# A change to a kernel

A Trainium2 kernel in raw Bass. Each change is traced through the code before it is run; then its result is given, and at the end why.

## The inputs

From the reference program:

~~~python
D_MODEL = 1024
BATCH = 1
SEQ = 512
DEPTH = 2
CHUNK = 64
N_A_LAYERS = DEPTH // 2
N_B_LAYERS = DEPTH - N_A_LAYERS
A_WIDTH = 2 * D_MODEL
A_GROUP_LEN = 128
A_HEAD_CH = 128
A_HEADS = A_WIDTH // A_HEAD_CH
B_HEAD_DIM = 64
B_HEADS = D_MODEL // B_HEAD_DIM
B_WIDTH = B_HEADS * B_HEAD_DIM
B_PREV_CHUNKS = 8
B_BAND = (B_PREV_CHUNKS + 1) * CHUNK
B_LEFT_PAD = B_PREV_CHUNKS * CHUNK
REL_CLIP = 256
N_REL = 2 * REL_CLIP + 1
EPS = 1e-6
NEG_INF = -1e30
DEPTH_2 = 1
HG_HEADS = 8
HG_DIM = 128
HG_WIDTH = HG_HEADS * HG_DIM
HG_CHUNK = 32
MLA_HEADS = 8
QK_NOPE = 128
QK_ROPE = 64
QK_DIM = QK_NOPE + QK_ROPE
V_DIM = 128
Q_LORA = 3 * D_MODEL // 8
KV_LORA = D_MODEL // 4
MLA_WIDTH = MLA_HEADS * V_DIM
Q_BLOCK = 128
ROPE_THETA = 10000.0
N_BRANCH = 2
IN_SPLITS = (HG_WIDTH, HG_WIDTH, HG_WIDTH, HG_WIDTH,
             Q_LORA, KV_LORA, QK_ROPE, MLA_WIDTH,
             N_BRANCH * D_MODEL)
IN_COLS = sum(IN_SPLITS)
_drawn_inputs = setup_inputs
def setup_inputs(seed=0):
    out = dict(first_inputs(seed))
    for name, value in second_inputs(seed + 1).items():
        if name != "x":
            out[name + "_2"] = value
    return out
def setup_inputs(seed=0):
    import zlib
    import numpy as np
    out = dict(_drawn_inputs(seed))
    spreads = {}
    factors = {'a_norm_g': 3.305,
     'a_ln_g': 8.0,
     'a_ln_b': 8.0,
     'kv_norm_g': 8.0,
     'b_norm_g': 8.0,
     'final_norm_g': 2.71,
     'norm_g_2': 5.962,
     'b_gate_2': 8.0,
     'lb_logits_2': 8.0,
     'hg_norm_g_2': 28.646,
     'q_a_g_2': 8.0,
     'kv_a_g_2': 8.0,
     'final_norm_g_2': 7.745}
    for name, (base, spread) in spreads.items():
        noise = np.random.default_rng([zlib.crc32(name.encode()), seed]).standard_normal(out[name].shape)
        drawn = base * np.exp(spread * noise) if base else spread * noise
        out[name] = __import__('jax').numpy.asarray(drawn.astype(out[name].dtype))
    for name, factor in factors.items():
        out[name] = (out[name] * factor).astype(out[name].dtype)
    return out
~~~

## The kernel

This version passes the check below. Parts that the changes do not touch are left out, as marked.

~~~python
from contextlib import ExitStack
import numpy as np
import concourse.bass as bass
from concourse import mybir
F32 = mybir.dt.float32
F32R = mybir.dt.float32r
U32 = mybir.dt.uint32
ALU = mybir.AluOpType
ACT = mybir.ActivationFunctionType
P = 128
S = 512
D = 1024
KT = D // P
TT = S // P
AW = 2048
AH = AW // P
BH, BD = 16, 64
# ... lines 18 to 25 left out
MH = 8
QL, KL = 3, 2
DN_BANK = (1, 0, 2, 5, 4)
W2B = (0, 1, 3, 2)
NOPE, ROPE = 128, 64
EPS = 1e-6
NEG = -1e30
SLAB = 1024
LOOKAHEAD = 3
def slab_order():
    order = [("v", n) for n in range(16)] + [("uz", n) for n in range(32)] + [("w1", n) for n in range(16)]
# ... lines 37 to 39 left out
    for h in range(HH):
        order += [("hq", h), ("hf", h)] + ([("mz", h - 1)] if h >= 1 else [])
        order += ([("hv", TT + n) for n in range(TT)] if h == 0 else []) + [("hz", h)]
    order += [("dn", 0), ("dn", 1), ("mz", HH - 1), ("dn", 2), ("dn", 3), ("dn", 4), ("dn", 5)]
    order += [("g0", 0), ("pa", 0)]
    for h in range(MH - 1):
        order += [("qk", h), ("g0", h + 1)] + ([("uv", h // 2)] if h % 2 == 0 else []) + [("pa", h + 1)]
# ... lines 47 to 53 stand in the diff
KEPT = [("w3", m) for m in range(KT // 2)]
RING = {slab: n for n, slab in enumerate(slab for slab in ORDER if slab not in KEPT)}
# ... lines 56 to 61 stand in the diff
        return (QL * (2 - i % 2) + KL) * P
    return KL * 2 * P if name == "uv" else SLAB
# ... lines 64 to 78 stand in the diff
KW = [S - P * k for k in range(TT)]
KO = [sum(KW[:k]) for k in range(TT)]
AB = (2 * S, 5 * S + 2 * P)
AK = ((0, S, 2 * S, S + KW[1]), (2 * P + S, 2 * P, 0, 2 * P + KW[1]))
AO = [(0, 2)] * (PAIRS - 1) + [(7, 2)]
AQ = [[AK[q][TT - 1 - t] for t in range(TT)] for q in range(2)]
class Steps:
    def __init__(self, sem, names, rounds=1, prime=0):
        self.sem, self.names, self.rounds, self.prime = sem, list(names), rounds, prime
        self.n, self.next = len(self.names), 0
        assert len(set(self.names)) == self.n
    def did(self, name):
        assert self.names[self.next % self.n] == name, (name, self.names[self.next % self.n])
        self.next += 1
        return self.sem
    def at(self, name, r=0):
# ... lines 95 to 101 stand in the diff
            return where.enter_context(nc.sbuf_tensor(name, shape, dt))
        def sem(name):
            return ctx.enter_context(nc.semaphore(name))
        vec = sb("vec", [P, NVEC], F32)
        cst = sb("cst", [P, 2 * P + 1], F32)
        ident, ones, eps = cst[:, 0:P], cst[:, P:2 * P], cst[:, 2 * P:2 * P + 1]
# ... lines 108 to 111 left out
        whi = sb("whi", [P, 4, SLAB], F32R)
        wlo = sb("wlo", [P, 4, SLAB], F32R)
        hhi = sb("hhi", [P, KT, S], F32R)
        hlo = sb("hlo", [P, KT, S], F32R)
        with ExitStack() as scope:
            x0 = sb("x0", [P, KT, S], F32, scope)
            mzg = sb("mzg", [P, KT, S], F32, scope)
        yhi = sb("yhi", [P, AH, S], F32R)
# ... lines 120 to 124 left out
        ylo = sb("ylo", [P, AH, S], F32R)
        rtok = sb("rtok", [P, 3, TT], F32)
        rt1 = sb("rt1", [P, 3, TT], F32)
        rt2 = sb("rt2", [P, 8, TT], F32)
        rt3 = sb("rt3", [P, 3, 2, TT], F32)
        g12 = sb("g12", [P, KT], F32)
        with ExitStack() as scope:
            x = sb("x", [P, KT, S], F32, scope)
            nsq = sb("nsq", [P, 2, S], F32, scope)
            nacc = sb("nacc", [P, S], F32, scope)
            nr = sb("nr", [P, 2, S], F32, scope)
            adiag = nr[:, 1, :]
            nfull = sb("nfull", [P, 3, S], F32, scope)
            bb = sb("bb", [P, AH, P], F32, scope)
            wt_all = sb("wt_all", [P, AH, P], F32, scope)
        with ExitStack() as scope:
# ... lines 141 to 143 left out
            diag = sb("diag", [P, 2, S], F32, scope)
# ... lines 145 to 202 left out
        with ExitStack() as scope:
            lhi = sb("lhi", [P, QL + KL, S], F32R, scope)
            llo = sb("llo", [P, QL + KL, S], F32R, scope)
            mcg = sb("mcg", [P, 2, S], F32, scope)
# ... lines 207 to 213 left out
            with ExitStack() as part:
# ... lines 215 to 220 left out
                mph = sb("mph", [P, SW], F32R, part)
                mpl = sb("mpl", [P, SW], F32R, part)
                msm = sb("msm", [P, 4, TT], F32, part)
# ... lines 224 to 230 stand in the diff
        bank = [banks[:, i * S:(i + 1) * S] for i in range(8)]
        raw_loaded = [sem("raw_loaded0"), sem("raw_loaded1")]
        hi_done = sem("hi_done")
        lo_done = sem("lo_done")
# ... lines 235 to 241 stand in the diff
        def steps(name, names, rounds=1, prime=0):
            s = Steps(sem(name), names, rounds, prime)
            all_steps.append(s)
            return s
        def numbered(name, n):
            return [f"{name}{i}" for i in range(n)]
# ... lines 248 to 256 left out
        nbP = steps("nb_pe", ["tok", "wide"])
        nbA = steps("nb_act", ["root"] + numbered("hi", 2 * KT))
        nbV = steps("nb_dve", ["mean", "inv", "diag", "full0"]
                    + [name for k in range(1, 2 * KT) for name in (f"full{k}", f"lo{k - 1}")] + [f"lo{2 * KT - 1}"])
        n2P = steps("n2_pe", ["tok", "wide"])
# ... lines 262 to 269 stand in the diff
        vaV = steps("va_dve", ["mask", "aggr", "eps", "inv", "shift"])
        uzP = steps("uz_pe", ["mix0", "mix1", "turn0", "turn1"], 8, prime=1)
        uzA = steps("uz_act", ["vhi", "whi", "u0", "u1", "mixed0", "mixed1", "z0", "z1"], 8, prime=1)
        uzV = steps("uz_dve", ["norm", "vlo", "wlo"] + [f"{n}{q}" for q in range(2)
                    for n in ("affine", "gate", "y", "yhi", "ylo")], 8, prime=1)
# ... lines 275 to 320 left out
        mtP = steps("mt_pe", ["t", "o"], MH)
        mtA = steps("mt_act", ["phi"], MH)
        mtV = steps("mt_dve", ["plo", "y", "yhi", "ylo"], MH)
        mcA = steps("mc_act", ["gate"], KT)
        mcV = steps("mc_dve", ["part"], KT)
# ... lines 326 to 341 stand in the diff
                    eng.sem_inc(s.sem, s.prime * s.n)
        def col(name, i=0):
# ... lines 344 to 346 left out
        def parts(slab):
            if slab in RING:
# ... lines 349 to 354 stand in the diff
            def table(q, head):
                rows = rel_tab[head, :, :]
                sp.dma_start(tab[:, q, 0:S - BD], rows[:, 0:S - BD]).then_inc(ld_tab[q], 16)
                sp.dma_start(tab[BD:P, q, S - BD:S], rows[BD:P, S - BD:S]).then_inc(ld_tab[q], 16)
            for n in range(NSLAB):
                width = slab_width(n)
                if n < TT:
                    sp.dma_start(x0[:, 2 * n:2 * n + 2, :], xt[:, 2 * n:2 * n + 2, :]).then_inc(ld_x[n], 16)
                for q in range(2):
                    if n == AT["av", 2]:
                        sp.wait_ge(st_rel, 16)
                        sp.wait_ge(atM.sem, atM.all())
                        table(q, q)
                    for i in range(PAIRS - 1):
                        if n == AT["az", i] + 7:
                            sp.wait_ge(asV.sem, asV.at(f"max{q}", i))
                            table(q, 2 * i + 2 + q)
                for m in range(KT):
                    if n == AT["pa", m] + 7:
                        sp.wait_ge(mcV.sem, mcV.at("part", m))
                        sp.dma_start(tk[m, :, :], mcg[:, m % 2, :]).then_inc(st_t[m % 2], 16)
                    if m < 2 and n == AT["qk", MH - 1] + 6 + m:
                        sp.wait_ge(slab_used, AT["qk", MH - 1] + 1)
                        sp.wait_ge(st_t[m % 2], 16 * (KT // 2))
                        sp.dma_start(mgt[:, m % 2, :], tk[m, :, :]).then_inc(ld_t[m % 2], 16)
                    if m >= 2 and RING.get(LOADS[n]) == RING["pb", m - 2] + 5:
                        sp.wait_ge(mgV.sem, mgV.at("sum", m - 2))
                        sp.dma_start(mgt[:, m % 2, :], tk[m, :, :]).then_inc(ld_t[m % 2], 16)
# ... lines 383 to 393 stand in the diff
                width = slab_width(n)
                pool.wait_ge(hi_done, n + 1)
                hi, lo = parts(LOADS[n])
                nc.gpsimd.tensor_tensor(lo[:, 0:width], raw[:, n % 2, 0:width], f32(hi[:, 0:width]),
                                        ALU.subtract).then_inc(lo_done, 1)
        @block.tensor
        def _(pe):
            prime(pe, [uzP])
            def mm3(dst, a, b, first, last):
                nc.tensor.matmul(dst, a[0], b[0], start=first, stop=False)
                nc.tensor.matmul(dst, a[1], b[0], start=False, stop=False)
                return nc.tensor.matmul(dst, a[0], b[1], start=False, stop=last)
            def slab(name, i, dst, rhs, first=True, last=True, between=None, tiles=None, offset=0, heads=None,
                     ks=range(KT)):
# ... lines 408 to 413 left out
                        pe.wait_ge(heads.sem, heads.at("ylo", k))
# ... lines 415 to 430 left out
            def mean_squares():
                pe.wait_ge(proV.sem, proV.at(f"acc{KT - 1}"))
                pe.wait_ge(proV.sem, proV.at("bb"))
                for t in range(TT):
                    tok = nc.tensor.matmul(bank[4][:, t:t + 1], acc0[:, t * P:(t + 1) * P], ones[:, 0:1], start=True,
# ... lines 436 to 447 left out
                        pe.wait_ge(proV.sem, proV.at("mean"))
                        pe.wait_ge(n0[2].sem, n0[2].at("mean"))
# ... lines 450 to 460 left out
            for i in range(0, 8):
# ... lines 462 to 470 left out
                pe.wait_ge(uzV.sem, uzV.at("wlo", i))
                for q in range(2):
                    pe.wait_ge(uzA.sem, uzA.at(f"mixed{q}", i - 1))
                    cols = slice(q * P, (q + 1) * P)
# ... lines 475 to 505 left out
                            pe.wait_ge(w1V.sem, w1V.at("lo", k))
# ... lines 507 to 519 left out
                            pe.wait_ge(w1V.sem, w1V.at("acc", KT - 1))
# ... lines 521 to 525 left out
                            pe.wait_ge(nbV.sem, nbV.at("diag"))
                            nc.tensor.matmul(bank[3], ones, adiag, start=True, stop=True).then_inc(nbP.did("wide"), 1)
# ... lines 528 to 575 left out
            pe.wait_ge(auV.sem, auV.at("ylo", PAIRS - 2))
# ... lines 577 to 609 left out
                        pe.wait_ge(n2V.sem, n2V.at("diag"))
                        nc.tensor.matmul(bank[3], ones, diag[:, 0, :], start=True, stop=True).then_inc(n2P.did("wide"), 1)
# ... lines 612 to 630 left out
                        pe.wait_ge(htV.sem, htV.at("diag", s - 1))
# ... lines 632 to 648 left out
                pe.wait_ge(hoA.sem, hoA.at("sq", u))
# ... lines 650 to 748 left out
                    pe.wait_ge(mcV.sem, mcV.at("part", r))
# ... lines 750 to 763 left out
            def ml_attended(s):
                pe.wait_ge(mtV.sem, mtV.at("plo", s))
                pe.wait_ge(mvV.sem, mvV.at("lo1", s // 2))
                cols = slice((s % 2) * P, (s % 2 + 1) * P)
# ... lines 768 to 771 left out
            def ml_values(p):
# ... lines 773 to 776 left out
                for t in range(TT):
                    cols = slice(t * P, (t + 1) * P)
# ... lines 779 to 783 left out
            def ml_scores(r):
                pe.wait_ge(mpV.sem, mpV.at("klo", r))
                pe.wait_ge(mrV.sem, mrV.at("lo1", r // 2))
                for t, (b, c) in enumerate([(5, QW[2]), (6, 0), (5, 0), (4, 0)]):
                    cols, keys, to = slice(t * P, (t + 1) * P), slice(0, QW[t]), bank[b][:, c:c + QW[t]]
# ... lines 789 to 794 left out
            for g, t in enumerate((0, QL)):
                for b in range(TT):
                    tok = nc.tensor.matmul(bank[6][:, g * TT + b:g * TT + b + 1], dsq[:, t, b * P:(b + 1) * P], ones[:, 0:1],
# ... lines 798 to 801 left out
            pe.wait_ge(dnV.sem, dnV.at("diag"))
            for g, b in enumerate((6, 3)):
                wide = nc.tensor.matmul(bank[b], ones, ddiag[:, g, :], start=True, stop=True)
# ... lines 805 to 808 left out
            for r in range(MH):
# ... lines 810 to 820 left out
                if r == 0:
                    pe.wait_ge(mcV.sem, mcV.at("part", 0))
                if r >= 1:
                    if r >= 2:
                        pe.wait_ge(mtV.sem, mtV.at("y", r - 2))
# ... lines 826 to 832 left out
                    slab("g1", 1, bank[2], h)
            ml_turned(MH - 1)
            pe.wait_ge(mgA.sem, mgA.at("gate", 0))
# ... lines 836 to 899 stand in the diff
            act.dma_start(cst[:, :], consts).then_inc(ld_vec, 16)
            prime(act, [uzA])
            cuts = iter(range(NSLAB))
            def cut():
                n = next(cuts, None)
                if n is None:
                    return
                width = slab_width(n)
                act.wait_ge(raw_loaded[n % 2], 16 * (n // 2 + 1))
                slab = LOADS[n]
                if slab in KEPT:
                    act.wait_ge(slab_used, AT["pa", KT - 1] + 1)
                elif RING[slab] >= 4:
                    act.wait_ge(slab_used, AT[FREED[RING[slab] - 4]] + 1)
                nc.scalar.activation(parts(slab)[0][:, 0:width], raw[:, n % 2, 0:width], ACT.Copy).then_inc(hi_done, 1)
            def used(name, i):
                act.wait_ge(slab_used, AT[name, i] + 1)
            act.wait_ge(ld_vec, 32)
            for j in range(TT):
                cut()
                act.wait_ge(ld_x[j], 16)
                for t in (2 * j, 2 * j + 1):
                    nc.scalar.activation(yhi[:, KT + t, :], x0[:, t, :], ACT.Copy,
                                         scale=col("a_g", t)).then_inc(proA.did(f"hi{t}"), 1)
# ... lines 924 to 933 left out
            act.wait_ge(proV.sem, proV.at("inv"))
            nc.scalar.activation(rtok[:, 2, :], rtok[:, 1, :], ACT.Sqrt).then_inc(proA.did("tok"), 1)
            act.wait_ge(n0[2].sem, n0[2].at("inv"))
            nc.scalar.activation(r0[:, 0, :], r0[:, 1, :], ACT.Sqrt).then_inc(n0[1].did("root"), 1)
            act.wait_ge(proA.sem, proA.at("tok"))
            for r in range(4):
# ... lines 940 to 947 left out
                for t in range(TT):
                    nc.scalar.activation(vraw[:, t, r * S:(r + 1) * S], bank[4 * (r % 2) + t], ACT.Gelu_apprx_tanh,
                                         scale=rtok[:, 2, t:t + 1]).then_inc(vA.did(f"gelu{t}"), 1)
# ... lines 951 to 956 left out
            act.wait_ge(vaV.sem, vaV.at("inv"))
# ... lines 958 to 969 left out
                act.wait_ge(uzV.sem, uzV.at("wlo", i))
# ... lines 971 to 990 left out
                    act.wait_ge(w1V.sem, w1V.at("acc", m - 2))
# ... lines 992 to 1037 left out
            act.wait_ge(nbV.sem, nbV.at("inv"))
# ... lines 1039 to 1103 left out
                    act.wait_ge(hoV.sem, hoV.at("ylo", u - 1))
# ... lines 1105 to 1217 left out
            act.wait_ge(dnV.sem, dnV.at("inv"))
# ... lines 1219 to 1229 left out
                    act.wait_ge(mgV.sem, mgV.at("lo", m - 2))
# ... lines 1231 to 1240 left out
            act.wait_ge(dnP.sem, dnP.at("wide"))
# ... lines 1242 to 1248 left out
            for r in range(MH):
# ... lines 1250 to 1259 left out
                if even:
                    act.wait_ge(mrV.sem, mrV.at("sum", p))
                    for q in range(2):
                        rows = slice(ROPE * q, ROPE * (q + 1))
# ... lines 1264 to 1270 left out
                if even:
                    used("uv", p)
                    if r >= 1:
                        act.wait_ge(mtP.sem, mtP.at("o", r - 1))
                    for b in range(2):
                        nc.scalar.activation(mv2[:, 0, 2 * b:2 * b + 2, :], bank[b].rearrange("p (t v) -> p t v", t=2),
                                             ACT.Copy).then_inc(mvA.did(f"hi{b}"), 1)
                    cut()
                act.wait_ge(msV.sem, msV.at("neg", r))
                for t in range(TT):
                    row = msc[:, QO[t]:QO[t] + QW[t]]
                    e = nc.scalar.activation(row, row, ACT.Exp, bias=msm[:, 1, t:t + 1], accum_out=msm[:, 2, t:t + 1])
                e.then_inc(msA.did("exp"), 1)
            gate1(1)
            cut()
            ml_probabilities(MH - 1)
# ... lines 1287 to 1292 stand in the diff
                if m + 2 < KT:
                    gate1(m + 2)
                cut()
# ... lines 1296 to 1317 stand in the diff
            prime(dve, [uzV])
            def used(name, i):
                dve.wait_ge(slab_used, AT[name, i] + 1)
            def add_square(v, t, name="acc"):
                if t == 0:
                    V.tensor_copy(nacc[:, :], nsq[:, 0, :]).then_inc(v.did(f"{name}0"), 1)
                else:
                    dve.wait_ge(v.sem, v.at(f"{name}{t - 1}"))
                    V.tensor_tensor(nacc[:, :], nacc[:, :], nsq[:, t % 2, :], ALU.add).then_inc(v.did(f"{name}{t}"), 1)
            def cols(name, n, first=0):
                return [vec[:, VEC[name] + first + t:VEC[name] + first + t + 1] for t in range(n)]
# ... lines 1329 to 1351 left out
            for n in range(AH):
                last = V.scalar_tensor_tensor(bb[:, n, :], bank[4 + n // 4][:, (n % 4) * P:(n % 4 + 1) * P],
                                              cols("ln_b", 1, n)[0], bb[:, n, :], ALU.mult, ALU.add)
            last.then_inc(proV.did("bb"), 1)
            dve.wait_ge(proP.sem, proP.at("tok"))
            V.tensor_scalar(rtok[:, 0, :], bank[4][:, 0:TT], 1.0 / D, EPS, ALU.mult, ALU.add).then_inc(proV.did("mean"), 1)
            dve.wait_ge(proV.sem, proV.at("mean"))
            V.reciprocal(rtok[:, 1, :], rtok[:, 0, :]).then_inc(proV.did("inv"), 1)
            dve.wait_ge(proP.sem, proP.at("ms"))
            V.tensor_scalar(r0[:, 0, :], bank[5], 1.0 / D, EPS, ALU.mult, ALU.add).then_inc(n0[2].did("mean"), 1)
            dve.wait_ge(n0[2].sem, n0[2].at("mean"))
# ... lines 1363 to 1368 left out
            V.tensor_tensor(lb[:, 2, :], lb[:, 1, :], lb[:, 0, :], ALU.mult).then_inc(proV.did("low"), 1)
            dve.wait_ge(proV.sem, proV.at("low"))
            V.tensor_scalar(lb[:, 3, :], lb[:, 2, :], -1.0, 1.0, ALU.mult, ALU.add).then_inc(proV.did("high"), 1)
# ... lines 1372 to 1376 left out
            dve.wait_ge(n0[1].sem, n0[1].at("root"))
# ... lines 1378 to 1400 left out
            dve.wait_ge(vaA.sem, vaA.at("root"))
# ... lines 1402 to 1414 left out
                dve.wait_ge(uzA.sem, uzA.at("whi", i))
                V.tensor_tensor(wtlo[:, :, :], wt[:, :, :], f32(wthi[:, :, :]), ALU.subtract).then_inc(uzV.did("wlo"), 1)
# ... lines 1417 to 1443 left out
                dve.wait_ge(w1A.sem, w1A.at("sq", m))
                if m == 0:
                    V.tensor_copy(nacc[:, :], nsq[:, 0, :]).then_inc(w1V.did("acc"), 1)
                else:
                    dve.wait_ge(w1V.sem, w1V.at("acc", m - 1))
                    V.tensor_tensor(nacc[:, :], nacc[:, :], nsq[:, m % 2, :], ALU.add).then_inc(w1V.did("acc"), 1)
                dve.wait_ge(w1A.sem, w1A.at("hi", m))
                V.scalar_tensor_tensor(hlo[:, m, :], x[:, m, :], cols("kv_g", KT)[m], f32(hhi[:, m, :]), ALU.mult,
                                       ALU.subtract).then_inc(w1V.did("lo"), 1)
            dve.wait_ge(nbP.sem, nbP.at("tok"))
            V.tensor_scalar(rt1[:, 0, :], bank[1][:, 0:TT], 1.0 / D, EPS, ALU.mult, ALU.add).then_inc(nbV.did("mean"), 1)
            dve.wait_ge(nbV.sem, nbV.at("mean"))
            V.reciprocal(rt1[:, 1, :], rt1[:, 0, :]).then_inc(nbV.did("inv"), 1)
            dve.wait_ge(nbA.sem, nbA.at("root"))
            V.tensor_tensor(adiag.rearrange("p (t n) -> p t n", n=P), ident.unsqueeze(1).to_broadcast([P, TT, P]),
                            rt1[:, 2, :].unsqueeze(2).to_broadcast([P, TT, P]), ALU.mult).then_inc(nbV.did("diag"), 1)
            dve.wait_ge(nbP.sem, nbP.at("wide"))
# ... lines 1461 to 1504 left out
                V.tensor_copy(hhi[:, i, :], ay[:, :]).then_inc(auV.did("yhi"), 1)
                dve.wait_ge(auV.sem, auV.at("yhi", i))
                V.tensor_tensor(hlo[:, i, :], ay[:, :], f32(hhi[:, i, :]), ALU.subtract).then_inc(auV.did("ylo"), 1)
# ... lines 1508 to 1546 left out
            V.tensor_tensor(g12[:, :], vec[:, VEC["fin1"]:VEC["fin1"] + KT], vec[:, VEC["n2_g"]:VEC["n2_g"] + KT],
                            ALU.mult).then_inc(w2V.did("gain"), 1)
# ... lines 1549 to 1555 left out
                    dve.wait_ge(w2A.sem, w2A.at(("sq" if name == "acc" else "sqg") + str(m)))
# ... lines 1557 to 1561 left out
            dve.wait_ge(n2P.sem, n2P.at("tok"))
            V.tensor_scalar(rt2[:, 0, :], bank[0][:, 0:TT], 1.0 / D, EPS, ALU.mult, ALU.add).then_inc(n2V.did("mean"), 1)
            dve.wait_ge(n2V.sem, n2V.at("mean"))
            V.reciprocal(rt2[:, 5, :], rt2[:, 0, :]).then_inc(n2V.did("inv"), 1)
            dve.wait_ge(n2V.sem, n2V.at("inv"))
            V.scalar_tensor_tensor(rt2[:, 1, :], bank[0][:, TT:2 * TT], 1.0 / D, rt2[:, 5, :], ALU.mult,
                                   ALU.mult).then_inc(n2V.did("part"), 1)
            dve.wait_ge(n2V.sem, n2V.at("part"))
# ... lines 1570 to 1574 left out
            dve.wait_ge(n2A.sem, n2A.at("root"))
            V.tensor_tensor(diag[:, 0, :].rearrange("p (t n) -> p t n", n=P), ident.unsqueeze(1).to_broadcast([P, TT, P]),
                            rt2[:, 6, :].unsqueeze(2).to_broadcast([P, TT, P]), ALU.mult).then_inc(n2V.did("diag"), 1)
            dve.wait_ge(n2P.sem, n2P.at("wide"))
# ... lines 1579 to 1603 left out
                dve.wait_ge(hoA.sem, hoA.at("root", u))
# ... lines 1605 to 1609 left out
                V.tensor_copy(yhi[:, u, :], ho[:, 0, :]).then_inc(hoV.did("yhi"), 1)
                dve.wait_ge(hoV.sem, hoV.at("yhi", u))
                V.tensor_tensor(ylo[:, u, :], ho[:, 0, :], f32(yhi[:, u, :]), ALU.subtract).then_inc(hoV.did("ylo"), 1)
# ... lines 1613 to 1616 left out
                dve.wait_ge(htP.sem, htP.at("diag", s))
# ... lines 1618 to 1706 left out
                V.tensor_tensor(mt1[:, 0, :], src, mm[:, 1, :], ALU.mult).then_inc(steps_.did("turn"), 1)
# ... lines 1708 to 1717 left out
            def ml_probabilities(s):
# ... lines 1719 to 1721 left out
                for b, c, n in ((4, 0, KW[0]), (5, KW[0], KW[1]), (6, KW[0] + KW[1], KW[2] + KW[3])):
                    last = V.tensor_tensor(mpl[:, c:c + n], bank[b][:, 0:n], f32(mph[:, c:c + n]), ALU.subtract)
# ... lines 1724 to 1729 left out
                V.tensor_copy(yhi[:, KT + s, :], mt1[:, 1, :]).then_inc(mtV.did("yhi"), 1)
                dve.wait_ge(mtV.sem, mtV.at("yhi", s))
# ... lines 1732 to 1741 left out
            dve.wait_ge(dnP.sem, dnP.at("tok"))
# ... lines 1743 to 1745 left out
            dve.wait_ge(dnV.sem, dnV.at("mean"))
# ... lines 1747 to 1749 left out
            dve.wait_ge(dnA.sem, dnA.at("root"))
# ... lines 1751 to 1765 left out
            for r in range(MH):
# ... lines 1767 to 1774 left out
                        dve.wait_ge(mtV.sem, mtV.at("ylo", r - 2))
# ... lines 1776 to 1780 left out
                if even:
                    for q in range(2):
                        of, to = slice(ROPE * q, ROPE * (q + 1)), slice(ROPE * (1 - q), ROPE * (2 - q))
# ... lines 1784 to 1803 left out
                V.reciprocal(msm[:, 3, :], msm[:, 2, :]).then_inc(msV.did("inv"), 1)
                dve.wait_ge(msV.sem, msV.at("inv", r))
# ... lines 1806 to 1808 left out
                last.then_inc(msV.did("p"), 1)
                if r < MH - 1:
# ... lines 1811 to 1826 stand in the diff
                used("pb", m)
                dve.wait_ge(mgA.sem, mgA.at("gate", m))
                V.tensor_tensor(mcg[:, m % 2, :], bank[m % 2], mcg[:, m % 2, :], ALU.mult).then_inc(mgV.did("b"), 1)
                dve.wait_ge(ld_t[m % 2], 16 * (m // 2 + 1))
                dve.wait_ge(mgV.sem, mgV.at("b", m))
                V.tensor_tensor(mcg[:, m % 2, :], mcg[:, m % 2, :], mgt[:, m % 2, :], ALU.add).then_inc(mgV.did("sum"), 1)
# ... lines 1833 to 1879 stand in the diff
    k, c = wm.shape
    a = wm.reshape(k // D, KT, P, c // P, P)
    return a.transpose(3, 0, 2, 1, 4).reshape(-1, P, SLAB)
# ... lines 1883 to 1888 left out
def _weights(i):
# ... lines 1890 to 1901 left out
    for h in range(MH):
        parts = [uq[h, :, :, :NOPE].reshape(P, -1)]
# ... lines 1904 to 1915 left out
def _tables():
    f = np.float32
    p, c = np.arange(P)[:, None], np.arange(S)[None, :]
    consts = np.concatenate([np.eye(P, dtype=f), np.ones((P, P), f), np.full((P, 1), EPS, f)], axis=1)
# ... lines 1920 to 1924 left out
    inv = f(10000.0) ** (-np.arange(0, ROPE, 2, dtype=f) / f(ROPE))
    ang = np.arange(S, dtype=f)[None, :] * inv[:, None]
    cos, sin = np.cos(ang), np.sin(ang)
    turn = np.concatenate([cos, cos, cos, cos])
    across = np.concatenate([sin, -sin, sin, -sin])
    return consts, np.concatenate([starts, causal, *cross], axis=1).astype(f), np.stack([later, turn, across], axis=1).astype(f)
def kernel(**inputs):
    import concourse.bacc as _bacc
    from concourse.bass_utils import run_bass_kernel_spmd as _run
    i = {name: np.asarray(a) for name, a in inputs.items()}
# ... lines 1935 to 1941 stand in the diff
        "xt": i["x"][0].T.reshape(KT, P, S).transpose(1, 0, 2),
        "w": _weights(i),
        "vecs": np.concatenate(vecs, axis=1),
# ... lines 1945 to 1950 stand in the diff
    nc = _bacc.Bacc("TRN2", target_bir_lowering=False, num_devices=1)
    args = [nc.dram_tensor(n, a.shape, F32, kind="ExternalInput").ap() for n, a in arrays.items()]
# ... lines 1953 to 1959 stand in the diff
~~~

## The check

Each version is built for the chip and then run in the instruction-level simulator with its race detector on. The run must end, and the outputs must be finite and agree with the reference within bounds. A version can fail by a data race, a semaphore race, a deadlock, NaN or inf, wrong values, a read of memory that it has not written, or a refusal by the build. The simulator fills memory that was never written with NaN and refuses most reads of bytes that still belong to an earlier tile.

## Change 1, to the kernel above

~~~diff
--- before.py
+++ after.py
@@ -47,7 +47,7 @@
     order += [("qk", MH - 1), ("g1", 0), ("g1", 1), ("g1", 2)]
     for m in range(KT):
         order += [("pb", m)] + ([("g1", m + 3)] if m + 3 < KT else [])
-    return order + [("w3", n) for n in range(KT)]
+    return order + [("w3", n) for n in (0, 1, 2, 3, 6, 7, 4, 5)]
 ORDER = slab_order()
 NSLAB = len(ORDER)
 AT = {slab: n for n, slab in enumerate(ORDER)}
@@ -56,6 +56,7 @@
 LOADS = [got for slab in RING for got in ([slab, ("w3", slab[1])] if slab in [("pb", m) for m in range(KT // 2)] else [slab])]
 LD = {slab: n for n, slab in enumerate(LOADS)}
 FREED = list(RING)
+assert [RING["w3", n] % 4 for n in range(TT, KT)] == list(range(TT))
 def slab_width(n):
     name, i = LOADS[n]
     if name == "qk":
@@ -64,15 +65,12 @@
 VEC, _at = {}, 0
 for _name, _cols in [("a_g", KT), ("ln_g", AH), ("ln_b", AH), ("kv_g", KT), ("b_g", KT), ("fin1", KT),
                      ("n2_g", KT), ("gate", 2 * KT), ("lb0", HH), ("lb1", HH), ("hg_g", 1), ("qa_g", QL),
-                     ("kva_g", KL), ("fin2", KT)]:
+                     ("kva_g", KL)]:
     VEC[_name] = _at
     _at += _cols
 NVEC = _at
-W3B = (2, 3, 0, 1)
-W3_ORDER = [(g, m) for g in range(2) for m in range(KT)]
-TOK_AT = 9
-OUT0 = [range(0), range(0, 2), range(2, 4), range(4, 6), range(6, 8), range(0)]
-HALF = [slice(S // 2 * g, S // 2 * (g + 1)) for g in range(2)]
+W3B = (2, 3, 4, 5, 6, 7, 0, 1)
+GROUPS = [(g, t) for g in range(2) for t in range(TT)]
 QW = [P * (q + 1) for q in range(TT)]
 QO = [sum(QW[:q]) for q in range(TT)]
 SW = sum(QW)
@@ -95,7 +93,7 @@
         return (r + self.prime) * self.n + (self.names.index(name) + 1)
     def all(self):
         return (self.rounds + self.prime) * self.n
-def build(nc, xt, w, vecs, ws, bs, relx, consts, masks_hg, masks_ml, xs, rel_tab, tk, out):
+def build(nc, xt, w, vecs, ws, bs, relx, fins, consts, masks_hg, masks_ml, xs, rel_tab, tk, out):
     ctx = ExitStack()
     with ctx:
         def sb(name, shape, dt, where=ctx):
@@ -224,7 +222,9 @@
         with ExitStack() as scope:
             sb("room_x2", [P, KT, S], F32, scope)
             mgt = sb("mgt", [P, 2, S], F32, scope)
-            sb("room_n", [P, 6, S], F32, scope)
+            sb("room_mcg", [P, 2, S], F32, scope)
+            fin1 = sb("fin1", [P, D], F32, scope)
+            fin2 = sb("fin2", [P, D], F32, scope)
             mgh = sb("mgh", [P, KT, S], F32R, scope)
             mgl = sb("mgl", [P, KT, S], F32R, scope)
         banks = ctx.enter_context(nc.psum_tensor("banks", [P, 8 * S], F32))
@@ -235,7 +235,7 @@
         slab_used = sem("slab_used")
         ld_vec, ld_ws, ld_bs, ld_wt = sem("ld_vec"), sem("ld_ws"), sem("ld_bs"), sem("ld_wt")
         ld_x = [sem(f"ld_x0_{p}") for p in range(KT // 2)]
-        ld_x1, ld_tab, ld_hm, ld_mm, ld_x3 = sem("ld_x1"), [sem("ld_tab0"), sem("ld_tab1")], sem("ld_hm"), sem("ld_mm"), sem("ld_x3")
+        ld_x1, ld_tab, ld_hm, ld_mm, ld_x3, ld_fin = sem("ld_x1"), [sem("ld_tab0"), sem("ld_tab1")], sem("ld_hm"), sem("ld_mm"), sem("ld_x3"), sem("ld_fin")
         st_x, st_rel, st_out = sem("st_x"), sem("st_rel"), sem("st_out")
         st_t, ld_t = [sem("st_t0"), sem("st_t1")], [sem("ld_t0"), sem("ld_t1")]
         all_steps = []
@@ -262,8 +262,8 @@
         n2A = steps("n2_act", ["root"] + numbered("hi", KT))
         n2V = steps("n2_dve", ["mean", "inv", "part", "eps", "inv2", "both", "diag", "full0"]
                     + [name for k in range(1, KT) for name in (f"full{k}", f"lo{k - 1}")] + [f"lo{KT - 1}"])
-        x3P = steps("x3_pe", ["wide"])
-        x3V = steps("x3_dve", ["diag"] + numbered("x", KT))
+        x3P = steps("x3_pe", ["turn0", "turn1"])
+        x3V = steps("x3_dve", numbered("x", KT))
         vA = steps("v_act", numbered("gelu", TT), 4)
         vV = steps("v_dve", numbered("stats", TT), 4)
         vaA = steps("va_act", ["root"])
@@ -326,16 +326,13 @@
         mgA = steps("mg_act", ["gate"], KT)
         mhA = steps("mh_act", ["hi"], KT)
         mgV = steps("mg_dve", ["b", "sum", "lo"], KT)
-        w3P = steps("w3_pe", numbered("m", KT) + ["tok0", "wide0", "tok1", "wide1"])
-        late = W3_ORDER[TOK_AT + 1:]
-        w3A = steps("w3_act", [f"sq{g}{m}" for g, m in W3_ORDER[:TOK_AT + 1]] + ["root0"]
-                    + [f"sq{g}{m}" for g, m in late] + ["root1"])
-        def sums(tiles):
-            return [name for g, m in tiles for name in ([f"x{g}{m}"] + ([f"acc{g}{m}"] if m < KT - 1 else []))]
-        w3V = steps("w3_dve", sums(W3_ORDER[:TOK_AT + 1]) + ["mean0", "inv0", "diag0"]
-                    + [name for j, tile in enumerate(late) for name in
-                       sums([tile]) + [f"out0{t}" for t in OUT0[j]]]
-                    + ["mean1", "inv1", "diag1"] + [f"out1{t}" for t in range(KT)])
+        w3P = steps("w3_pe", numbered("g", KT))
+        w3A = steps("w3_act", numbered("sq", TT)
+                    + [name for t in range(TT) for name in (f"sq{TT + t}", f"root{t}", f"low{t}")])
+        w3V = steps("w3_dve", ["x0"] + [name for t in range(1, TT) for name in (f"x{t}", f"gain{t - 1}")]
+                    + [f"x{TT}", f"gain{TT - 1}", "part"]
+                    + [name for t in range(TT) for name in
+                       ([f"x{TT + t}"] if t else []) + [f"mean{t}", f"inv{t}", f"high{t}"]])
         def prime(eng, those):
             for s in those:
                 if s.prime:
@@ -349,6 +346,8 @@
                 return whi[:, RING[slab] % 4, :], wlo[:, RING[slab] % 4, :]
             tiles = slice(2 * slab[1], 2 * slab[1] + 2)
             return [u[:, tiles, :].rearrange("p k n -> p (k n)") for u in (yhi, ylo)]
+        low_half = [u[:, 0:KT, :].rearrange("p (m j) n -> p m (j n)", j=2) for u in (yhi, ylo)]
+        w3_parts = (low_half, (whi, wlo))
         block = ctx.enter_context(nc.Block())
         @block.sync
         def _(sp):
@@ -383,11 +382,10 @@
                 if n >= 2:
                     sp.wait_ge(lo_done, n - 1)
                 sp.dma_start(raw[:, n % 2, 0:width], w[n, :, 0:width]).then_inc(raw_loaded[n % 2], 16)
-            for g in range(2):
-                for t in range(KT):
-                    sp.wait_ge(w3V.sem, w3V.at(f"out{g}{t}"))
-                    sp.dma_start(out[t, :, HALF[g]], x[:, t, HALF[g]]).then_inc(st_out, 16)
-            sp.wait_ge(st_out, 32 * KT)
+            for t in range(TT):
+                sp.wait_ge(w3V.sem, w3V.at(f"high{t}"))
+                sp.dma_start(out[t, :, S:D], x[:, TT + t, :]).then_inc(st_out, 16)
+            sp.wait_ge(st_out, 32 * TT)
         @block.gpsimd
         def _(pool):
             for n in range(NSLAB):
@@ -836,64 +834,47 @@
             slab("g1", 2, bank[3], h)
             pe.wait_ge(mtV.sem, mtV.at("y", MH - 2))
             ml_attended(MH - 1)
+            def residual_turned(g):
+                if g == 0:
+                    pe.wait_ge(ld_x3, 16)
+                    pe.wait_ge(mtV.sem, mtV.all())
+                else:
+                    pe.wait_ge(x3V.sem, x3V.at(f"x{TT - 1}"))
+                for t in range(TT):
+                    for k in range(TT):
+                        last = nc.tensor.transpose(bank[4 + t][:, k * P:(k + 1) * P], x[:, TT * g + k, t * P:(t + 1) * P], ident)
+                last.then_inc(x3P.did(f"turn{g}"), 1)
             pe.wait_ge(mvV.sem, mvV.all())
             for m in range(KT):
                 if m >= 2:
                     pe.wait_ge(mgV.sem, mgV.at("b", m - 2))
                 slab("pb", m, bank[m % 2], y_upper, heads=mtV if m == 0 else None)
-                if m == 1:
-                    pe.wait_ge(x3V.sem, x3V.at("diag"))
-                    nc.tensor.matmul(bank[5], ones, nfull[:, 1, :], start=True, stop=True).then_inc(x3P.did("wide"), 1)
+                if m == 2:
+                    residual_turned(0)
+                if m == 4:
+                    residual_turned(1)
                 if m + 3 < KT:
                     pe.wait_ge(mgA.sem, mgA.at("gate", m + 1))
                     slab("g1", m + 3, bank[3 - (m + 3) % 2], h)
-            def out_slab(at, ks=range(KT)):
-                g, m = W3_ORDER[at]
-                pe.wait_ge(lo_done, LD["w3", m] + 1)
-                hi, lo = parts(("w3", m))
+            def out_group(at, ks=range(KT)):
+                g, t = GROUPS[at]
+                pe.wait_ge(lo_done, max(LD["w3", TT * g + c] for c in range(TT)) + 1)
+                rows = slice(t * P, (t + 1) * P)
                 for k in ks:
                     if at == 0:
                         pe.wait_ge(mgV.sem, mgV.at("lo", k))
-                    cols = slice(k * P, (k + 1) * P)
-                    last = mm3(bank[W3B[at % 4]][:, HALF[0]], (hi[:, cols], lo[:, cols]),
-                               (mgh[:, k, HALF[g]], mgl[:, k, HALF[g]]), k == 0, k == KT - 1)
-                if KT - 1 not in ks:
-                    return
-                if g == 0:
-                    last.then_inc(w3P.did(f"m{m}"), 1)
-                else:
-                    last.then_inc(slab_used, 1)
-            def out_tokens(g):
-                pe.wait_ge(w3V.sem, w3V.at(f"acc{g}{KT - 2}"))
-                pe.wait_ge(w3A.sem, w3A.at(f"sq{g}{KT - 1}"))
-                for b in range(2):
-                    blk = slice(S // 2 * g + P * b, S // 2 * g + P * (b + 1))
-                    to = bank[7][:, 2 * g + b:2 * g + b + 1]
-                    nc.tensor.matmul(to, nacc[:, blk], ones[:, 0:1], start=True, stop=False)
-                    tok = nc.tensor.matmul(to, nsq[:, (KT - 1) % 2, blk], ones[:, 0:1], start=False, stop=True)
-                tok.then_inc(w3P.did(f"tok{g}"), 1)
-            def out_wide(g):
-                pe.wait_ge(w3V.sem, w3V.at(f"diag{g}"))
-                nc.tensor.matmul(bank[6 - g][:, HALF[0]], ones, nr[:, 0, HALF[g]], start=True,
-                                 stop=True).then_inc(w3P.did(f"wide{g}"), 1)
+                    last = mm3(bank[W3B[at]], (mgh[:, k, rows], mgl[:, k, rows]),
+                               [u[:, :, k * P:(k + 1) * P] for u in w3_parts[g]], k == 0, k == KT - 1)
+                if KT - 1 in ks:
+                    last.then_inc(w3P.did(f"g{at}"), 1)
             pe.wait_ge(mgA.sem, mgA.all())
-            for at in range(2):
-                out_slab(at, done_keys)
-            pe.wait_ge(mgV.sem, mgV.at("b", KT - 2))
-            out_slab(2, done_keys)
-            for at in range(3):
-                out_slab(at, last_key)
-            for at in range(3, 2 * KT):
-                if at >= 4:
-                    g, m = W3_ORDER[at - 4]
-                    pe.wait_ge(w3V.sem, w3V.at(f"x{g}{m}"))
-                out_slab(at)
-                if at == TOK_AT:
-                    out_tokens(0)
-                if at == TOK_AT + 1:
-                    out_wide(0)
-            out_tokens(1)
-            out_wide(1)
+            out_group(0, done_keys)
+            out_group(1, done_keys)
+            out_group(0, last_key)
+            out_group(1, last_key)
+            pe.wait_ge(x3V.sem, x3V.all())
+            for at in range(2, KT):
+                out_group(at)
         @block.scalar
         def _(act):
             act.dma_start(vec[:, :], vecs).then_inc(ld_vec, 16)
@@ -1287,6 +1268,8 @@
             cut()
             act.wait_ge(mtP.sem, mtP.all())
             act.dma_start(x[:, :, :], xs).then_inc(ld_x3, 16)
+            act.dma_start(fin1[:, :], fins[0, :].partition_broadcast(P)).then_inc(ld_fin, 16)
+            act.dma_start(fin2[:, :], fins[1, :].partition_broadcast(P)).then_inc(ld_fin, 16)
             for m in range(KT):
                 act.wait_ge(mgV.sem, mgV.at("sum", m))
                 nc.scalar.activation(mgh[:, m, :], mcg[:, m % 2, :], ACT.Copy).then_inc(mhA.did("hi"), 1)
@@ -1296,22 +1279,21 @@
                 cut()
                 if m < len(KEPT):
                     cut()
-            def square(g, m):
-                act.wait_ge(w3V.sem, w3V.at(f"x{g}{m}"))
-                if m >= 2:
-                    act.wait_ge(w3V.sem, w3V.at(f"acc{g}{m - 2}"))
-                nc.scalar.activation(nsq[:, m % 2, HALF[g]], x[:, m, HALF[g]], ACT.Square).then_inc(w3A.did(f"sq{g}{m}"), 1)
-            def root(g):
-                act.wait_ge(w3V.sem, w3V.at(f"inv{g}"))
-                nc.scalar.activation(rt1[:, 2, 2 * g:2 * g + 2], rt1[:, 1, 2 * g:2 * g + 2],
-                                     ACT.Sqrt).then_inc(w3A.did(f"root{g}"), 1)
-            for at, (g, m) in enumerate(W3_ORDER):
-                if at < KT:
+            for at, (g, t) in enumerate(GROUPS):
+                if at < 2:
                     cut()
-                square(g, m)
-                if at == TOK_AT:
-                    root(0)
-            root(1)
+                    cut()
+                act.wait_ge(w3V.sem, w3V.at(f"x{at}"))
+                nc.scalar.activation(mgt[:, at % 2, :], x[:, at, :], ACT.Square,
+                                     accum_out=rt3[:, 0, g, t:t + 1]).then_inc(w3A.did(f"sq{at}"), 1)
+                if g == 1:
+                    act.wait_ge(w3V.sem, w3V.at(f"inv{t}"))
+                    nc.scalar.activation(rt1[:, 2, t:t + 1], rt1[:, 1, t:t + 1], ACT.Sqrt).then_inc(w3A.did(f"root{t}"), 1)
+                    act.wait_ge(w3A.sem, w3A.at(f"root{t}"))
+                    nc.scalar.activation(x[:, t, :], x[:, t, :], ACT.Copy,
+                                         scale=rt1[:, 2, t:t + 1]).then_inc(w3A.did(f"low{t}"), 1)
+                    act.wait_ge(w3A.sem, w3A.at(f"low{t}"))
+                    act.dma_start(out[t, :, 0:S], x[:, t, :]).then_inc(st_out, 16)
         @block.vector
         def _(dve):
             V = nc.vector
@@ -1811,16 +1793,16 @@
                     part0(r + 1)
             ml_probabilities(MH - 1)
             ml_output(MH - 1)
-            dve.wait_ge(mtP.sem, mtP.all())
-            V.tensor_tensor(nfull[:, 1, :].rearrange("p (t n) -> p t n", n=P), ident.unsqueeze(1).to_broadcast([P, TT, P]),
-                            rt2[:, 7, :].unsqueeze(2).to_broadcast([P, TT, P]), ALU.mult).then_inc(x3V.did("diag"), 1)
-            def normed(k):
-                V.scalar_tensor_tensor(x[:, k, :], x[:, k, :], cols("fin1", KT)[k], bank[5], ALU.mult,
-                                       ALU.mult).then_inc(x3V.did(f"x{k}"), 1)
+            def normed(at):
+                g, t = GROUPS[at]
+                V.scalar_tensor_tensor(x[:, at, :], bank[4 + t], rt2[:, 7, t:t + 1], fin1[:, S * g:S * (g + 1)], ALU.mult,
+                                       ALU.mult).then_inc(x3V.did(f"x{at}"), 1)
             for m in range(KT):
                 if m == 3:
-                    dve.wait_ge(ld_x3, 16)
-                    dve.wait_ge(x3P.sem, x3P.at("wide"))
+                    dve.wait_ge(ld_fin, 32)
+                    dve.wait_ge(x3P.sem, x3P.at("turn0"))
+                if m == 5:
+                    dve.wait_ge(x3P.sem, x3P.at("turn1"))
                 if 3 <= m < 7:
                     normed(2 * m - 6)
                     normed(2 * m - 5)
@@ -1833,47 +1815,27 @@
                 dve.wait_ge(mhA.sem, mhA.at("hi", m))
                 V.tensor_tensor(mgl[:, m, :], mcg[:, m % 2, :], f32(mgh[:, m, :]), ALU.subtract).then_inc(mgV.did("lo"), 1)
             dve.wait_ge(x3V.sem, x3V.all())
-            def residual(g, m):
-                if g == 0:
-                    dve.wait_ge(w3P.sem, w3P.at(f"m{m}"))
-                else:
-                    used("w3", m)
-                V.tensor_tensor(x[:, m, HALF[g]], x[:, m, HALF[g]], bank[W3B[W3_ORDER.index((g, m)) % 4]][:, HALF[0]],
-                                ALU.add).then_inc(w3V.did(f"x{g}{m}"), 1)
-                if m == KT - 1:
-                    return
-                dve.wait_ge(w3A.sem, w3A.at(f"sq{g}{m}"))
-                if m == 0:
-                    V.tensor_copy(nacc[:, HALF[g]], nsq[:, 0, HALF[g]]).then_inc(w3V.did(f"acc{g}0"), 1)
-                else:
-                    dve.wait_ge(w3V.sem, w3V.at(f"acc{g}{m - 1}"))
-                    V.tensor_tensor(nacc[:, HALF[g]], nacc[:, HALF[g]], nsq[:, m % 2, HALF[g]],
-                                    ALU.add).then_inc(w3V.did(f"acc{g}{m}"), 1)
-            def factors(g):
-                two = slice(2 * g, 2 * g + 2)
-                dve.wait_ge(w3P.sem, w3P.at(f"tok{g}"))
-                V.tensor_scalar(rt1[:, 0, two], bank[7][:, two], 1.0 / D, EPS, ALU.mult, ALU.add).then_inc(w3V.did(f"mean{g}"), 1)
-                dve.wait_ge(w3V.sem, w3V.at(f"mean{g}"))
-                V.reciprocal(rt1[:, 1, two], rt1[:, 0, two]).then_inc(w3V.did(f"inv{g}"), 1)
-                dve.wait_ge(w3A.sem, w3A.at(f"root{g}"))
-                V.tensor_tensor(nr[:, 0, HALF[g]].rearrange("p (t n) -> p t n", n=P), ident.unsqueeze(1).to_broadcast([P, 2, P]),
-                                rt1[:, 2, two].unsqueeze(2).to_broadcast([P, 2, P]), ALU.mult).then_inc(w3V.did(f"diag{g}"), 1)
-            def finished(g, t):
-                V.scalar_tensor_tensor(x[:, t, HALF[g]], x[:, t, HALF[g]], cols("fin2", KT)[t], bank[6 - g][:, HALF[0]],
-                                       ALU.mult, ALU.mult).then_inc(w3V.did(f"out{g}{t}"), 1)
-            for at, (g, m) in enumerate(W3_ORDER):
-                residual(g, m)
-                if at == TOK_AT:
-                    factors(0)
-                if at > TOK_AT:
-                    if at == TOK_AT + 2:
-                        dve.wait_ge(w3P.sem, w3P.at("wide0"))
-                    for t in OUT0[at - TOK_AT - 1]:
-                        finished(0, t)
-            factors(1)
-            dve.wait_ge(w3P.sem, w3P.at("wide1"))
-            for t in range(KT):
-                finished(1, t)
+            def gained(t):
+                dve.wait_ge(w3A.sem, w3A.at(f"sq{t}"))
+                V.tensor_tensor(x[:, t, :], x[:, t, :], fin2[:, 0:S], ALU.mult).then_inc(w3V.did(f"gain{t}"), 1)
+            for at, (g, t) in enumerate(GROUPS):
+                dve.wait_ge(w3P.sem, w3P.at(f"g{at}"))
+                V.tensor_tensor(x[:, at, :], x[:, at, :], bank[W3B[at]], ALU.add).then_inc(w3V.did(f"x{at}"), 1)
+                if 1 <= at <= TT:
+                    gained(at - 1)
+                if at == TT:
+                    V.tensor_scalar(rt3[:, 1, 0, :], rt3[:, 0, 0, :], 1.0 / D, EPS, ALU.mult, ALU.add).then_inc(w3V.did("part"), 1)
+                    dve.wait_ge(w3V.sem, w3V.at("part"))
+                if g == 1:
+                    one = slice(t, t + 1)
+                    dve.wait_ge(w3A.sem, w3A.at(f"sq{at}"))
+                    V.scalar_tensor_tensor(rt1[:, 0, one], rt3[:, 0, 1, one], 1.0 / D, rt3[:, 1, 0, one], ALU.mult,
+                                           ALU.add).then_inc(w3V.did(f"mean{t}"), 1)
+                    dve.wait_ge(w3V.sem, w3V.at(f"mean{t}"))
+                    V.reciprocal(rt1[:, 1, one], rt1[:, 0, one]).then_inc(w3V.did(f"inv{t}"), 1)
+                    dve.wait_ge(w3A.sem, w3A.at(f"root{t}"))
+                    V.scalar_tensor_tensor(x[:, at, :], x[:, at, :], rt1[:, 2, one], fin2[:, S:D], ALU.mult,
+                                           ALU.mult).then_inc(w3V.did(f"high{t}"), 1)
         for s in all_steps:
             assert s.next % s.n == 0 and s.next, s.names
 def _feature_slabs(wm):
@@ -1935,7 +1897,7 @@
     vecs = [i[n].reshape(-1, P).T for n in ("a_norm_g", "a_ln_g", "a_ln_b", "kv_norm_g", "b_norm_g",
                                             "final_norm_g", "norm_g_2", "b_gate_2")]
     vecs += [i["lb_logits_2"][0].reshape(-1, P).T, i["lb_logits_2"][1].reshape(-1, P).T]
-    vecs += [i[n].reshape(-1, P).T for n in ("hg_norm_g_2", "q_a_g_2", "kv_a_g_2", "final_norm_g_2")]
+    vecs += [i[n].reshape(-1, P).T for n in ("hg_norm_g_2", "q_a_g_2", "kv_a_g_2")]
     rel = i["b_rel_bias"][0][:, ::-1]
     consts, masks_hg, masks_ml = _tables()
     arrays = {
@@ -1945,6 +1907,7 @@
         "ws": np.pad(i["a_w_s"][0].transpose(2, 0, 1), ((0, 0), (0, 2), (0, 0))),
         "bs": i["a_b_s"][0],
         "relx": np.pad(rel, ((0, 0), (255, 0)), mode="edge")[:, :RELX],
+        "fins": np.stack([i["final_norm_g"], i["final_norm_g_2"]]),
         "consts": consts, "masks_hg": masks_hg, "masks_ml": masks_ml,
     }
     arrays = {n: np.ascontiguousarray(a) for n, a in arrays.items()}
@@ -1953,7 +1916,7 @@
     args.append(nc.dram_tensor("x_kept", (P, KT, S), F32, kind="Internal").ap())
     args.append(nc.dram_tensor("rel_tab", (BH, P, S), F32, kind="Internal").ap())
     args.append(nc.dram_tensor("parts_kept", (KT, P, S), F32, kind="Internal").ap())
-    args.append(nc.dram_tensor("out", (KT, P, S), F32, kind="ExternalOutput").ap())
+    args.append(nc.dram_tensor("out", (TT, P, D), F32, kind="ExternalOutput").ap())
     build(nc, *args)
     r = _run(nc, [arrays], core_ids=[0])
-    return np.asarray(r.results[0]["out"]).reshape(D, S).T.reshape(1, S, D)
+    return np.asarray(r.results[0]["out"]).reshape(1, S, D)
~~~

### Trace

1. The diff, hunk by hunk.
 - `slab_order`: the last w3 slabs become 0,1,2,3,6,7,4,5.
 - New assert on the `RING` slots of w3 4–7.
 - `fin2` leaves `vec`; `W3B` holds eight banks; `GROUPS` is (half g, token block t).
 - `build` gains `fins`; `room_n` becomes `room_mcg`, `fin1`, `fin2`.
 - New `ld_fin`; new names in `x3P`, `w3P`, `w3A`, `w3V`; `x3V` loses `diag`.
 - `low_half`/`w3_parts`: w3 slabs as [P,4,1024] views.
 - SP: four stores of the high half, total wait on `st_out`.
 - PE: `residual_turned` transposes x into banks 4–7; `out_group` puts tokens on partitions.
 - ACT: two broadcast loads; squares into `mgt` with `accum_out` in `rt3`; low halves scaled and stored.
 - DVE: `normed`, `gained`, per-token factors.
 - Host: `fins`, output shape.

2. Slab order and slots. The non-kept tail of `RING` runs g1 7, pb5, pb6, pb7, w3 6, 7, 4, 5. With N ring slabs, w3 4 is N-2, so the assert needs N mod 4 = 2; then 4,5,6,7 sit at 0,1,2,3. Part of `slab_order` is left out, so N cannot be counted here. Each slab still waits for the one four ring places earlier: w3 6 for g1 7, w3 5 for pb7. All of those precede w3, so dropping `slab_used` increments for w3 starves no wait; `used("w3", m)` has gone too.

3. Are there enough cuts? From pb0 on there are 8 pb, 5 g1 and 8 w3 loads, 21 in all. The ACT loop prints `cut()` twice per m plus one for m < 4, which is 20, and the tail adds four. That is 24, and `next(cuts, None)` forgives a surplus. The four tail cuts come before the wait on `x1`, while group 4 first needs w3 4–7. No cycle there.

4. Layout of the weights. A slab column k*P+j holds input feature 128k+p and output feature 128m+j. `u[:, :, k*P:(k+1)*P]` is [P,4,128]: 512 moving columns, in order m then j. Kept slab m occupies tiles 2m and 2m+1 of `yhi`, which `(m j) n -> m (j n)` joins to 1024. For g=1 the slot order equals the feature order by the assert. Output is 512 fp32 per partition, exactly one 2 KiB bank, as the Trainium skill's PSUM page limits a matmul.

5. Transposes. For g=0, tile x[:, k, 128t:128t+128] goes to bank 4+t columns 128k. Each bank is thus token block t, features 0–511. `normed(t)` multiplies by `rt2[:, 7, t:t+1]` and `fin1[:, 0:S]`, matching the old token factor times feature gain. It overwrites x[:, 0..3] only after `turn0`, when all sixteen reads are finished. g=1 reads x[:, 4..7], still untouched, after `x3V.at("x3")`, so its banks have been drained. Several transposes into one bank overwrite disjoint columns and accumulate nothing.

6. Can that handshake deadlock? DVE does normed 0,1 at m=3 and 2,3 at m=4, before its wait for pb4. PE waits for x3 at m=4 after issuing pb4. DVE iteration 3 needs pb3, g1 3, SP's reload of `tk[3]` and `hi(3)`; PE has already issued the matmuls, the reload waits for `sum` 1, and ACT does not need g1 7 for them. `turn1` is awaited only at DVE m=5. The chain advances. At m=2 PE awaits `ld_x3`, started by ACT after `mtP.all()`, and `mtV.all()`, reached before DVE's loop.

7. Output banks. Groups 0 and 1 use banks 2 and 3, last holding g1 7 and g1 6; `pe.wait_ge(mgA.sem, mgA.all())` covers their reads. Groups 2–5 use banks 4–7, closed by `x3V.all()`. Groups 6 and 7 use banks 0 and 1: `mgV.at("lo", 7)` was awaited in group 0's last key, after DVE read pb6 and pb7. The removed wait on `b` 6 is thereby subsumed. Groups 0 and 1 stay open together in different banks, so neither `first_mm` clears the other.

8. New space. `mgt` covers 8S–10S, `room_mcg` 10S–12S, `fin1` 12S–14S, `fin2` 14S–16S; 6S in total as `room_n` was. If the MLA scope shares the base, `lhi` and `llo` fill 10S and `mcg` sits exactly under `room_mcg`, so the live gate is spared. Total size is unchanged.

9. Who still uses 12S–16S when ACT loads the gains? The load follows `act.wait_ge(mtP.sem, mtP.all())`, so PE's attention reads are over. DVE may still be in the last `ml_output`, writing `mt1[:, 1, :]` and reading it for `yhi`/`ylo`. The declaration of `mt1` is in left-out lines, so whether it lies under `fin1` is not visible. The earlier tail wrote `nfull[:, 1, :]`, at 14S, on DVE itself, after its own wait for `mtP.all()`. This place stays open, without evidence of an overlap.

10. Scratch `mgt`. ACT's square 0 follows `x0`, which follows DVE's last `sum`, so old reads are over. Do squares 0 and 2 collide? `x2` follows `gain0` in `w3V`, and `gain0` waits for `sq0`. `x3` follows `gain1`; `x4` follows `gain2`; `x5` follows `gain3`. Ordered throughout.

11. DVE order against names: x0; x1,gain0; x2,gain1; x3,gain2; x4,gain3,part; mean0,inv0,high0; x5 and so on. This equals the `w3V` list. ACT gives sq0–3, then sq4,root0,low0 to sq7,root3,low3, equal to `w3A`.
 The Trainium skill's VectorE page warns that DVE's own read after write needs a semaphore. `gained(t)` waits for `sq{t}`, which waited for `x{t}`; `mean` waits for `part`; `inv` for `mean`; `high` for `root`, after its square. ACT's `low` comes after `inv`, hence after `gain`, and waits for `root`.

12. Values. The sum of squares is `part` (g=0, /D + EPS) plus the g=1 sum over D; reciprocal then square root. Low half: (x·fin2)·r; high half: x·r·fin2. The squares are taken before the gain. `rt3[:, 0, g, t]` is written for every t before its read.

13. Stores. SP sends four and ACT four, each adding 16: `32 * TT` = 128 = 8·16. Only the total is awaited, so increments from two queues cannot satisfy it early. Output [4,128,1024] reshapes straight to [1,512,1024]. Argument order `relx, fins, consts` agrees with `arrays`, and `NVEC` shrinks together with `vecs`.

14. Weighing. Arithmetic, banks, handshakes and counts close. What remains is the gain load beside the last `ml_output` (step 9), whose deciding declaration is unseen, and the ring count behind the assert. The riskiest new access whose lines are visible is the transpose into banks 4–7, closed by `pe.wait_ge(mtV.sem, mtV.all())`. A pass is the likelier forecast; a data race under `fin1` is the main alternative.

Verdict before the run: it passes the check (chance of passing: 70 in 100).

### Result

The version passed the check. It also gave the right result on a Trainium2 chip.

## Why change 1 passed

A near version failed with a data race:

~~~text
RaceCondition: Single-core race (core 0)
READ(mcg) without proper synchronization with prior op WRITE(fin1) that updates ld_fin to 16, but this READ only waited on ld_fin >= 0. The prior op is SDMA packets on HWDGE queue of Activation (qActDynamicHW) engines 0,1,2,3,4,5,6,7,8,9,10,11,12,13,14,15 (#28 on engine 0).
Prior Instruction I-9774 : ACT DMACopy out=[dt.float32@fin1_set:[[1024, 128], [1, 1024]]] in=[dt.float32@fins_set:[[0, 128], [1, 1024]]] queue=qActDynamicHW mode=Copy oob_is_err=True cce_op=AluOpType.bypass single_packet=False ant_dge_precooked=True  update:S[ld_fin]+=16
[cut]
~~~

From that version to this one:

~~~diff
--- before.py
+++ after.py
@@ -48,5 +48,5 @@
     for m in range(KT):
         order += [("pb", m)] + ([("g1", m + 3)] if m + 3 < KT else [])
-    return order + [("w3", n) for n in range(KT)]
+    return order + [("w3", n) for n in (0, 1, 2, 3, 6, 7, 4, 5)]
 ORDER = slab_order()
 NSLAB = len(ORDER)
@@ -57,4 +57,5 @@
 LD = {slab: n for n, slab in enumerate(LOADS)}
 FREED = list(RING)
+assert [RING["w3", n] % 4 for n in range(TT, KT)] == list(range(TT))
 def slab_width(n):
     name, i = LOADS[n]
@@ -222,6 +223,6 @@
             sb("room_x2", [P, KT, S], F32, scope)
             mgt = sb("mgt", [P, 2, S], F32, scope)
+            sb("room_mcg", [P, 2, S], F32, scope)
             fin1 = sb("fin1", [P, D], F32, scope)
-            sb("room_mcg", [P, 2, S], F32, scope)
             fin2 = sb("fin2", [P, D], F32, scope)
             mgh = sb("mgh", [P, KT, S], F32R, scope)
@@ -858,5 +859,5 @@
             def out_group(at, ks=range(KT)):
                 g, t = GROUPS[at]
-                pe.wait_ge(lo_done, LD["w3", TT * g + TT - 1] + 1)
+                pe.wait_ge(lo_done, max(LD["w3", TT * g + c] for c in range(TT)) + 1)
                 rows = slice(t * P, (t + 1) * P)
                 for k in ks:
~~~

The place that could most easily have broken is the load of the final gains. ACT starts `fin1` and `fin2` before the `pb` loop, while `mcg` is still live: DVE multiplies the gate in `mcg[:, m % 2, :]` and adds `mgt`, and ACT copies the sum into `mgh`. DVE's first `dve.wait_ge(ld_fin, 32)` comes at m = 3, so earlier readers of `mcg` wait for no gain load.

`sb("room_mcg", [P, 2, S], F32, scope)`, placed before `fin1`, keeps the two apart. After `room_x2` (8S) and `mgt` (2S) it fills 10S to 12S, where `mcg` lies behind `lhi` and `llo` (5S each). The gains then fill 12S to 16S.

In the near version `fin1` stood before `room_mcg`, at 10S to 12S, on `mcg` itself. Its message names that overlap: a READ of `mcg`, having waited only on `ld_fin >= 0`, against the WRITE of `fin1` by I-9774. The reading instruction is cut off; likely it is DVE's multiply or add, or ACT's copy. The rule comes from the message: a read must be ordered with the DMA write to the same bytes. The addresses come from the code.

The trace in hindsight. The forecast was right. Step 8 decided it: it put `room_mcg` at 10S to 12S, under the live gate. It rested on an assumption, "If the MLA scope shares the base"; the near version's message, with `fin1` overlapping `mcg`, bears that out.



Step 2 could not count the ring because of left-out lines; the build got past the assert, which settles the slots. Step 9 rested on the unseen declaration of `mt1`; the race detector found no conflict there. Step 14 called the transposes the riskiest access, while the fault that the near version's run showed is the one closed by step 8.

To carry over. When a change loads new data early into a scope that reuses an older scope's bytes, add up both scopes' offsets in declaration order. Check that every buffer still being read or written lies outside the loaded bytes, for instance under an unused placeholder, or that its readers and writers are ordered with the load.
